# A change to a kernel

A Trainium2 kernel in raw Bass. Each change is traced through the code before it is run; then its result is given, and at the end why.

## The inputs

From the reference program:

~~~python
D_MODEL = 1024
BATCH = 1
SEQ = 256
DEPTH = 2
CHUNK = 64
HEAD_DIM = 64
ROPE_THETA = 10000.0
NORM_EPS = 1e-6
A_GROUPS = 4
A_WIDTH = A_GROUPS * HEAD_DIM
A_BLOCK = 128
B_Q_HEADS = 8
B_KV_HEADS = 2
B_WINDOW = 128
B_WIN_CHUNKS = B_WINDOW // CHUNK
C_HEADS = 4
C_LATENT = 128
C_IDX_HEADS = 4
C_IDX_DIM = 64
C_TOPK_MAX = 256
C_Q_BLOCK = 128
D_GROUPS = 4
D_GROUP_DIM = 64
D_WIDTH = D_GROUPS * D_GROUP_DIM
D_POOL_SIZES = (2, 4, 8, 16)
N_BRANCH = 4
FFN_HIDDEN = ((-(-8 * D_MODEL // 3) + 255) // 256) * 256
IN_SIZES = (
    2 * A_WIDTH,
    B_Q_HEADS * HEAD_DIM,
    B_KV_HEADS * HEAD_DIM,
    B_KV_HEADS * HEAD_DIM,
    C_HEADS * HEAD_DIM,
    C_LATENT,
    C_IDX_HEADS * C_IDX_DIM,
    C_IDX_DIM,
    C_IDX_HEADS,
    D_WIDTH,
    N_BRANCH * D_MODEL,
)
IN_WIDTH = int(sum(IN_SIZES))
kernel_name = 'hybrid_gated_streaming_block'
~~~

The reference program's inputs, by name, type and shape:

~~~text
x: float32 [1, 256, 1024]
positions: int32 [1, 256]
norm_mix: float32 [2, 1024]
w_in: float32 [2, 1024, 6340]
a_v_gain: float32 [2, 256]
a_w_spatial: float32 [2, 4, 128, 128]
a_b_spatial: float32 [2, 4, 128]
a_w_out: float32 [2, 256, 1024]
b_q_gain: float32 [2, 64]
b_k_gain: float32 [2, 64]
b_sinks: float32 [2, 8]
b_w_out: float32 [2, 512, 1024]
c_q_gain: float32 [2, 64]
c_k_gain: float32 [2, 64]
c_latent_gain: float32 [2, 128]
c_w_uk: float32 [2, 128, 64]
c_w_uv: float32 [2, 128, 64]
c_w_out: float32 [2, 256, 1024]
d_w_group: float32 [2, 4, 64, 64]
d_scale: float32 [2, 256]
d_w_out: float32 [2, 256, 1024]
w_o: float32 [2, 1024, 1024]
norm_ffn: float32 [2, 1024]
w_gate_up: float32 [2, 1024, 5632]
w_down: float32 [2, 2816, 1024]
~~~

## The kernel

This version passes the check below. Parts that the changes do not touch are left out, as marked.

~~~python
from contextlib import ExitStack
import numpy as np
import concourse.bass as bass
from concourse import mybir
F32 = mybir.dt.float32
F32R = mybir.dt.float32r
I32 = mybir.dt.int32
ALU = mybir.AluOpType
ACT = mybir.ActivationFunctionType
AX_X = mybir.AxisListType.X
P = 128
D_MODEL = 1024
SEQ = 256
DEPTH = 2
CHUNK = 64
HD = 64
# ... lines 17 to 23 left out
TB = SEQ // P
KT = D_MODEL // P
C_ZA, C_BQ, C_BK, C_BV, C_CQ, C_LAT, C_IQ, C_IK, C_IW, C_ZD, C_ZG = (
    0, 512, 1024, 1152, 1280, 1536, 1664, 1920, 1984, 1988, 2244)
IN_WIDTH = C_ZG + 4 * D_MODEL
N = 512
PIECES = 4
FC = 256
NF = FFN // FC
SCALE = HD ** -0.5
# ... lines 34 to 38 left out
PROJ = [("idx", C_LAT, C_ZD - C_LAT), ("kv", C_BK, N), ("bq", C_BQ, N), ("za", C_ZA, N), ("zd", C_ZD, 256)]
# ... lines 40 to 42 left out
def plan_units():
# ... lines 44 to 47 left out
    for j, (name, _, _) in enumerate(PROJ):
        add(("proj", name), [("in", PROJ[j][1], PROJ[j][2], h) for h in range(2)])
# ... lines 50 to 67 left out
UNITS, FIRST = plan_units()
NU = len(UNITS)
RING = 5
assert NU % RING == 0
SLOT = []
for kind, _, _, k in UNITS:
    SLOT.append(SLOT[-1] if kind == "half" and k == 1 else len(set(SLOT)))
# ... lines 75 to 78 left out
ATTN = [("B", 0, 0), ("B", 0, 1), ("B", 1, 0), ("B", 1, 1), ("C", 0, 0), ("C", 0, 1)]
def turned_blocks(i):
    return 1 if ATTN[i][0] == "B" else ATTN[i][2] + 1
def main_uses():
# ... lines 83 to 85 left out
        for tb in range(TB):
            uses.append(((*name, tb), 2 * pair + tb))
        pair = 1 - pair
    for name, _, _ in PROJ:
        chunk(("proj", name))
# ... lines 91 to 106 left out
def mixer_uses():
    def turned(stage):
        return [((stage, tb, h), (2 + h) if tb == 0 else h) for tb in range(TB) for h in range(2)]
    uses = turned("hT")
# ... lines 111 to 115 left out
    for i, (m, _, tb) in enumerate(ATTN):
# ... lines 117 to 126 left out
        for tb in range(TB):
# ... lines 128 to 132 left out
    for name, bank in uses:
# ... lines 134 to 150 left out
HALVED = 2
# ... lines 152 to 155 left out
    def __init__(self, sem, per_layer, early=0):
        self.sem, self.per_layer, self.early = sem, per_layer, early
    def nth(self, l, n):
        return self.sem, l * self.per_layer + (n + self.early)
def trunk_kernel(nc, x, positions, norm_mix, w_in, a_v_gain, a_w_spatial, a_b_spatial, a_w_out,
# ... lines 161 to 164 left out
    with ExitStack() as ctx:
        def sb(name, shape, dt=F32):
            return ctx.enter_context(nc.sbuf_tensor(name, shape, dt))
        def sem(name):
            return ctx.enter_context(nc.semaphore(name))
        ring_at = -(-nc.sbuf_base // 32) * 32
        w_lo = sb("w_lo", [P, RING, PIECES, N], F32R)
        w_raw = nc.alloc_sbuf_tensor_at("w_raw", [P, RING, PIECES, N], F32, offset=ring_at)
        w_hi = sb("w_hi", [P, RING, PIECES, N], F32R)
        xs = sb("xs", [P, TB, D_MODEL])
        act_hi = sb("act_hi", [P, KT, SEQ], F32R)
        act_lo = sb("act_lo", [P, KT, SEQ], F32R)
# ... lines 177 to 225 left out
        g_mix = sb("g_mix", [P, KT])
# ... lines 227 to 236 left out
        big = ctx.enter_context(nc.psum_tensor("big", [P, 4, N], F32))
        mix = ctx.enter_context(nc.psum_tensor("mix", [P, 4, N], F32))
# ... lines 239 to 243 left out
            return early[-1]
        landed = [signal(f"landed{s}", 16 * sum(dmas_of(u) for u in UNITS[s::RING])) for s in range(RING)]
        gain_in = signal("gain_in", 16)
        params_in = signal("params_in", 16 * N_PARAMS)
        late_params_in = signal("late_params_in", 16 * N_LATE_PARAMS)
        x_in = [[sem(f"x_in{tb}{h}") for h in range(2)] for tb in range(TB)]
        pos_in = sem("pos_in")
        mid_in = signal("mid_in", 32)
        hi_ready = sem("hi_ready")
# ... lines 253 to 258 stand in the diff
        place_free = signal("place_free", NU)
        main_full = [signal(f"main_full{b}", MAIN_PER[b]) for b in range(4)]
        main_drained = [signal_from_1(f"main_drained{b}", MAIN_PER[b]) for b in range(4)]
        mix_full = [signal(f"mix_full{b}", MIX_PER[b]) for b in range(4)]
        mix_drained = [signal_from_1(f"mix_drained{b}", MIX_PER[b]) for b in range(4)]
        squares = {n: signal(f"squares_{n}", 1 if n[0] in "KQ" else 2) for n in NORMS}
        ms_ready = signal("ms_ready", len(NORMS))
        rstd_ready = signal("rstd_ready", len(NORMS))
        scales_ready = signal("scales_ready", 2)
        act_hi_ready = signal("act_hi_ready", 12)
# ... lines 269 to 294 left out
        alone_dve, alone_pe, alone_sp, alone_act = (sem(f"alone_{e}") for e in ("dve", "pe", "sp", "act"))
        def main_bank(*use):
            return MAIN[use][0]
        def mix_bank(*use):
            return MIX[use][0]
# ... lines 300 to 308 left out
        def mix_is_full(l, *use):
            bank, n = MIX[use]
            return mix_full[bank].nth(l, n + 1)
# ... lines 312 to 314 left out
        def mix_is_free(l, *use):
            bank, n = MIX[use]
            return mix_drained[bank].nth(l, n)
        def unit_landed(l, u):
            s = u % RING
            return landed[s].nth(l, 16 * sum(dmas_of(q) for q in UNITS[s:u + 1:RING]))
        def parts_split(l, u, half=1):
            n = l * NU + u + 1
            return n + min(n, HALVED) - (1 - half)
        def high_part(l, u, half=1):
            return (hi_ready if half else first_high), l * NU + u + 1
        def low_part(l, u, half=1):
            return lo_ready, parts_split(l, u, half)
        def gained_low(l, stage, tb, h):
            n = 2 * h + tb if (l, stage) == (0, "hT") else 2 * tb + h
            return act_lo_ready.nth(l, (0 if stage == "hT" else 4) + n + 1)
        def halves_of(l, u):
            return [(0, 0, 2), (1, 2, 4)] if l * NU + u < HALVED else [(1, 0, unit_pieces(u))]
        def unit_pieces(u):
            return PIECES // 2 if UNITS[u][0] == "half" else PIECES
        def unit_cols(u):
            return UNITS[u][2] if UNITS[u][0] == "in" else N
        def splits_in(l, slot):
            if slot >= SLOTS - 2:
                return [(l + 1, slot - SLOTS + 2)] if l + 1 < DEPTH else []
            if slot == AT["wo", 0] + 1:
# ... lines 341 to 343 left out
        def arrived(u):
            return w_raw[:, u % RING, 0:unit_pieces(u), 0:unit_cols(u)]
# ... lines 346 to 349 left out
        def tok(tb):
            return slice(tb * P, (tb + 1) * P)
        def keys(tb):
            return P * (tb + 1)
        def mask_cols(tb):
            return slice(0, P) if tb == 0 else slice(P, P + SEQ)
# ... lines 356 to 383 left out
        def _(sp):
            def load_positions():
                sp.dma_start(pos_i[:], positions[0].rearrange("(t p) -> p t", p=P),
                             allow_slow_non_contiguous=True).then_inc(pos_in, 16)
            def load_tokens(tb, h):
                cols = slice(h * N, (h + 1) * N)
                sp.dma_start(xs[:, tb, cols], x[0, tok(tb), cols]).then_inc(x_in[tb][h], 16)
            def load_unit(l, u):
                kind, a, b, h = UNITS[u]
                s = u % RING
# ... lines 394 to 410 stand in the diff
                    sp.dma_start(dst.rearrange("p (k c) n -> p k (c n)", k=2),
                                 w_out[a][l].rearrange("(k p) n -> p k n", p=P)).then_inc(landed[s].sem, 16)
                elif kind == "half":
                    sp.dma_start(dst[:, 0:2], w_out[a][l, h * P:(h + 1) * P, :].rearrange("p (c n) -> p c n", c=2)
                                 ).then_inc(landed[s].sem, 16)
                elif kind == "out4":
                    sp.dma_start(dst, w_out[a][l, :, b * N:(b + 1) * N].rearrange("(k p) n -> p k n", p=P)
                                 ).then_inc(landed[s].sem, 16)
                elif kind == "wo":
                    sp.dma_start(dst, w_o[l, rows, a * N:(a + 1) * N].rearrange("(k p) n -> p k n", p=P)
                                 ).then_inc(landed[s].sem, 16)
                elif kind == "gu":
                    for half in range(2):
                        c0 = half * FFN + a * FC
                        sp.dma_start(dst[:, :, half * FC:(half + 1) * FC],
                                     w_gate_up[l, rows, c0:c0 + FC].rearrange("(k p) n -> p k n", p=P)
                                     ).then_inc(landed[s].sem, 16)
                else:
                    sp.dma_start(dst.rearrange("p (k c) n -> p k (c n)", k=2),
                                 w_down[l, a * FC:(a + 1) * FC, :].rearrange("(k p) n -> p k n", p=P)
                                 ).then_inc(landed[s].sem, 16)
            def load_gain(l):
                if l == 0:
                    sp.dma_start(gain_rows, norm_mix[0].rearrange("(k p) -> k p", p=P)).then_inc(gain_in.sem, 16)
                    return
                sp.wait_ge(*act_lo_ready.nth(l - 1, 4))
                sp.dma_start(g_mix[:], norm_mix[l].rearrange("(k p) -> p k", p=P),
                             allow_slow_non_contiguous=True).then_inc(gain_in.sem, 16)
            def load_params(l):
# ... lines 440 to 449 left out
                for dst, src in params:
                    sp.dma_start(dst, src, allow_slow_non_contiguous=True).then_inc(params_in.sem, 16)
            def load_late_params(l):
# ... lines 453 to 458 left out
                    (s_grp[:], d_scale[l].rearrange("(a p) -> p a", p=P)),
                    (b_sp[:], a_b_spatial[l].rearrange("g i -> i g")),
                    (g_ffn[:], norm_ffn[l].rearrange("(k p) -> p k", p=P)),
                )
                assert len(params) == N_LATE_PARAMS
                for dst, src in params:
                    sp.dma_start(dst, src, allow_slow_non_contiguous=True).then_inc(late_params_in.sem, 16)
            def load_middle(l):
                sp.wait_ge(*main_is_drained(l, "proj", "kv", 1))
                sp.dma_start(v_mid[0:CHUNK], v_b[CHUNK:P, 0]).then_inc(mid_in.sem, 16)
# ... lines 469 to 478 stand in the diff
                    load_unit(l, u)
                    if (l, u) == (0, RING):
                        load_params(0)
                    if (l, u) == (0, RING + 2):
                        load_late_params(0)
                    if u == FIRST["gate", "A", 1] and l + 1 < DEPTH:
                        load_gain(l + 1)
                    if u == FIRST["gate", "A", 0] + 2:
                        load_middle(l)
            for tb in range(TB):
                for c in range(2):
                    sp.wait_ge(*main_drained[main_bank("dn", c, tb)].nth(DEPTH, 0))
                    cols = slice(c * N, (c + 1) * N)
                    sp.dma_start(out[0, tok(tb), cols], xs[:, tb, cols]).then_inc(stored, 16)
            sp.wait_ge(stored, 2 * TB * 16)
        @block.gpsimd
        def _(pool):
# ... lines 496 to 578 left out
                    if (l, name) == (0, "mix"):
                        averages_of_pools()
                    else:
                        power(l, name)
        @block.scalar
        def _(act):
            def tables():
                act.wait_ge(const_angles, ANGLE_STEPS)
                nc.scalar.activation(sin_t[:, :, 1, :], reduced[:, 0], ACT.Sin).then_inc(const_sin, 1)
                nc.scalar.activation(cos_t[:, :, 0, :], reduced[:, 1], ACT.Sin).then_inc(const_sin, 1)
# ... lines 589 to 594 stand in the diff
                        act.wait_ge(*unit_landed(l, u))
                        nc.scalar.activation(high(u)[:, a:b], arrived(u)[:, a:b], ACT.Copy).then_inc(hi_ready, 1)
            def sum_squares(name, col, src, dst):
                nc.scalar.activation(dst, src, ACT.Square, accum_out=ss[:, NORMS.index(name), col:col + 1]
                                     ).then_inc(squares[name].sem, 1)
            def x_squares(l, name, tb):
                if name == "ffn":
                    for c in range(2):
                        act.wait_ge(*main_is_drained(l, "wo", c, tb))
                else:
                    for h in range(2):
                        act.wait_ge(x_in[tb][h], 16)
                    for c in range(2):
                        act.wait_ge(*main_drained[main_bank("dn", c, tb)].nth(l, 0))
                spare = gates[:, tb] if (l, name) == (0, "mix") else (logits, probs)[tb][:]
# ... lines 610 to 618 stand in the diff
            def high_gained(l, stage, tb, halves=range(2)):
                for h in halves:
                    act.wait_ge(*mix_is_drained(l, stage, tb, h))
                    nc.scalar.activation(act_hi[:, 4 * h:4 * h + 4, tok(tb)], by4(sq[:, h, :]), ACT.Copy
                                         ).then_inc(act_hi_ready.sem, 1)
            def high_merged(l, tb):
                for h in range(2):
                    act.wait_ge(*mix_is_full(l, "mT", tb, h))
                    nc.scalar.activation(act_hi[:, 4 * h:4 * h + 4, tok(tb)],
                                         by4(mix[:, mix_bank("mT", tb, h), :]), ACT.Copy, scale=0.5
                                         ).then_inc(act_hi_ready.sem, 1)
            def project_out(l, name, tb):
                bank = main_bank("proj", name, tb)
                z = big[:, bank, :]
                r = rstd[:, NORMS.index("mix"), tb:tb + 1]
                drained = main_drained[bank].sem
                act.wait_ge(*main_is_full(l, "proj", name, tb))
                if name == "idx":
                    if tb == 0:
                        act.wait_ge(*rstd_ready.nth(l, NORMS.index("mix") + 1))
                    nc.scalar.activation(lat[:, tb, :], z[:, 0:P], ACT.Copy, scale=r)
                    nc.scalar.activation(heads_a[:, tb, 0:5, :],
                                         z[:, P:P + 5 * HD].rearrange("p (h d) -> p h d", d=HD), ACT.Copy,
                                         scale=r)
                    nc.scalar.activation(idx_w[:, tb, :], z[:, P + 5 * HD:P + 5 * HD + 4], ACT.Copy, scale=r
                                         ).then_inc(drained, 1)
                    act.wait_ge(*main_is_drained(l, "proj", name, tb))
                    sum_squares("lat", tb, lat[:, tb, :], junk[:, tok(tb)])
                elif name == "kv":
                    nc.scalar.activation(heads_b[:, tb, 0:2, :],
                                         z[:, 0:P].rearrange("p (h d) -> p h d", d=HD), ACT.Copy, scale=r)
                    nc.scalar.activation(v_b[:, tb, :], z[:, P:2 * P], ACT.Copy, scale=r)
                    nc.scalar.activation(heads_b[:, tb, 2:6, :],
                                         z[:, 2 * P:4 * P].rearrange("p (h d) -> p h d", d=HD), ACT.Copy,
                                         scale=r).then_inc(drained, 1)
                    act.wait_ge(*main_is_drained(l, "proj", name, tb))
# ... lines 655 to 657 left out
                elif name == "bq":
                    act.wait_ge(*mix_is_full(l, "TI", 1))
                    nc.scalar.activation(heads_a[:, tb, :, :], z.rearrange("p (h d) -> p h d", d=HD),
                                         ACT.Copy, scale=r).then_inc(drained, 1)
                    act.wait_ge(*main_is_drained(l, "proj", name, tb))
# ... lines 663 to 665 left out
                elif name == "za":
                    nc.scalar.activation(za[:, tb, :], z, ACT.Copy, scale=r).then_inc(drained, 1)
                    act.wait_ge(*main_is_drained(l, "proj", name, tb))
                    nc.scalar.activation(merged[:, tb, 0:N], za[:, tb, :], ACT.Square,
                                         scale=float(np.sqrt(GELU_A))).then_inc(za_squared.sem, 1)
                else:
                    nc.scalar.activation(zd[:, tb, :], z[:, 0:256], ACT.Copy, scale=r).then_inc(drained, 1)
            def drain(l, dst, *use, src=None, func=ACT.Copy, scale=1.0):
                act.wait_ge(*mix_is_full(l, *use))
                nc.scalar.activation(dst, mix[:, mix_bank(*use), :] if src is None else src, func, scale=scale
                                     ).then_inc(mix_drained[mix_bank(*use)].sem, 1)
            def drain_pairs(l, name, first, banks, last_cols=N):
                for k in range(banks):
                    n = last_cols if k == banks - 1 else N
                    drain(l, qk_t[:, first + 2 * k:first + 2 * k + n // SEQ, :], *((name, k) if name != "TC" else (name,)),
                          src=mix[:, mix_bank(*((name, k) if name != "TC" else (name,))), 0:n].rearrange("p (a t) -> p a t", t=SEQ))
            def gate_tanh(l, b, c, tb):
                bank = main_bank("gate", b, c, tb)
# ... lines 684 to 687 left out
                elif c == 0 and tb == 0:
                    act.wait_ge(*scales_ready.nth(l, 1))
                nc.scalar.activation(gates[:, tb, c, :], big[:, bank, :], ACT.Tanh, scale=rs_half[:, 0, tb:tb + 1]
                                     ).then_inc(main_drained[bank].sem, 1)
            def exps(l, i):
                _, _, tb = ATTN[i]
                act.wait_ge(*row_max.nth(l, i + 1))
                if i > 0:
                    act.wait_ge(*mix_is_full(l, "T", i - 1, turned_blocks(i - 1) - 1))
# ... lines 697 to 710 left out
            def y_high(l, dst, scale, *use, n=None):
                act.wait_ge(*mix_is_full(l, *use))
                src = mix[:, mix_bank(*use), :] if n is None else mix[:, mix_bank(*use), 0:n]
                return nc.scalar.activation(dst, src.rearrange("p (k t) -> p k t", k=2), ACT.Copy, scale=scale)
            def steps(l, s):
                for j, (name, _, _) in enumerate(PROJ):
# ... lines 717 to 719 left out
                if s == PE_AT["wT"]:
                    drain(l, spatial_t[:], "wT", src=by4(mix[:, mix_bank("wT"), :]))
                if s == PE_AT["latT"]:
                    drain(l, lat_t[:], "latT", src=mix[:, mix_bank("latT"), 0:SEQ])
                if s == PE_AT["TI"]:
                    drain_pairs(l, "TI", 0, 2, SEQ)
                if s == PE_AT["kv"]:
                    kv = mix[:, mix_bank("kv"), 0:2 * P].rearrange("p (t v d) -> p t v d", t=TB, v=2)
                    act.wait_ge(*mix_is_full(l, "kv"))
                    nc.scalar.activation(heads_c[:, :, 0, :], kv[:, :, 0, :], ACT.Copy)
                    drain(l, v_c[:], "kv", src=kv[:, :, 1, :])
# ... lines 731 to 734 left out
                for tb in range(TB):
                    if s == PE_AT[f"idx{tb}"]:
                        if tb == 1:
                            act.wait_ge(*indexed.nth(l, 1))
                        for odd in range(2):
                            drain(l, logits[:, odd::2, 0:keys(tb)], "idx", tb, odd,
                                  src=score_view(mix_bank("idx", tb, odd), tb), func=ACT.Relu, scale=SCALE * 0.5)
# ... lines 742 to 755 left out
                if s == PE_AT["TQ"]:
                    for kv in range(2):
                        bank = mix_bank("TQ", kv)
                        drain(l, chunked_queries(kv).rearrange("p (c a q) -> p a c q", a=2, q=CHUNK), "TQ", kv,
                              src=mix[:, bank, :].rearrange("p (a c q) -> p a c q", a=2, q=CHUNK))
# ... lines 761 to 767 left out
                if s == PE_AT["mixed"]:
                    drain(l, mixed[:], "mixed", src=mix[:, mix_bank("mixed"), :].rearrange("p (a t) -> p a t", a=2))
                if s == PE_AT["yaT"]:
                    y_high(l, y_ac_hi[:], 0.5, "yaT").then_inc(y_hi.sem, 1)
                if s == PE_AT["ydT"]:
                    for odd in range(2):
                        part = slice(HD * odd, HD * odd + HD)
                        act.wait_ge(*mix_is_full(l, "ydT", odd))
                        for a in range(2):
                            e = nc.scalar.activation(y_d_hi[part, a, :],
                                                     mix[part, mix_bank("ydT", odd), a * SEQ:(a + 1) * SEQ],
                                                     ACT.Copy, scale=s_grp[part, a:a + 1])
                    e.then_inc(y_hi.sem, 1)
                for i, (m, kv, tb) in enumerate(ATTN):
                    if s == T_AT[i]:
                        for k in range(turned_blocks(i)):
                            drain(l, probs_t[:, k], "T", i, k, src=by4(mix[:, mix_bank("T", i, k), :]))
                    if s == Y_AT[i]:
# ... lines 786 to 788 left out
                        y_high(l, hi[:, k0:k0 + 2, tok(tb)], 1.0, "Y", i, n=2 * P).then_inc(y_hi.sem, 1)
# ... lines 790 to 793 left out
                for f in range(NF):
                    if s == EVICT_AT[f]:
                        for tb in range(TB):
                            act.wait_ge(*mix_is_full(l, "hid", f, tb))
                            nc.scalar.activation(y_h_hi[:, 2 * (f % 2):2 * (f % 2) + 2, tok(tb)],
                                                 mix[:, mix_bank("hid", f, tb), 0:FC].rearrange("p (k t) -> p k t", k=2),
                                                 ACT.Copy).then_inc(hid_hi.sem, 1)
                    if s == HID_AT[f]:
                        for tb in range(TB):
                            if f == 0 and tb == 0:
                                act.wait_ge(*scales_ready.nth(l, 2))
                            act.wait_ge(*mix_is_full(l, "gu", f, tb))
                            if f >= 2:
                                act.wait_ge(*mix_is_drained(l, "gu", f - 2, tb))
                            nc.scalar.activation(gates[:, tb, 0, FC * (f % 2):FC * (f % 2) + FC],
                                                 mix[:, mix_bank("gu", f, tb), 0:FC], ACT.Tanh,
# ... lines 810 to 815 stand in the diff
                    first_gained(0, 0)
                    first_gained(1, 0)
                    split(0, 0, 1)
                    first_gained(0, 1)
                    first_gained(1, 1)
                    split(0, 1, 1)
                    x_squares(0, "mix", 0)
                for s in range(SLOTS):
                    if s in STEPS_FIRST or (l, s) == (0, 2):
                        steps(l, s)
# ... lines 826 to 847 left out
                if l + 1 < DEPTH:
                    for tb in range(TB):
                        high_gained(l + 1, "hT", tb)
                        x_squares(l + 1, "mix", tb)
        @block.vector
        def _(dve):
# ... lines 854 to 875 left out
            def gain_half(l, stage, tb, h):
                gain = g_mix if stage == "hT" else g_ffn
                dve.wait_ge(*mix_is_full(l, stage, tb, h))
                if tb == 1:
                    dve.wait_ge(*gained_low(l, stage, 0, h))
                bank = mix_bank(stage, tb, h)
                nc.vector.tensor_tensor(by4(sq[:, h, :]), by4(mix[:, bank, :]),
                                        over_tokens(gain[:, 4 * h:4 * h + 4]), ALU.mult
                                        ).then_inc(mix_drained[bank].sem, 1)
            def gain_low(l, stage, tb, h):
                dve.wait_ge(*act_hi_ready.nth(l, (0 if stage == "hT" else 8) + 2 * tb + h + 1))
                nc.vector.tensor_tensor(act_lo[:, 4 * h:4 * h + 4, tok(tb)], by4(sq[:, h, :]),
                                        act_hi[:, 4 * h:4 * h + 4, tok(tb)].bitcast(F32), ALU.subtract
                                        ).then_inc(act_lo_ready.sem, 1)
            def first_low(tb, h):
                bank = mix_bank("hT", tb, h)
                dve.wait_ge(*act_hi_ready.nth(0, 2 * h + tb + 1))
                for j in range(4):
                    k = 4 * h + j
                    ins = nc.vector.scalar_tensor_tensor(
                        out=act_lo[:, k, tok(tb)], in0=mix[:, bank, j * P:(j + 1) * P], scalar=g_mix[:, k:k + 1],
                        in1=act_hi[:, k, tok(tb)].bitcast(F32), op0=ALU.mult, op1=ALU.subtract)
                ins.then_inc(act_lo_ready.sem, 1)
                dve.wait_ge(*gained_low(0, "hT", tb, h)).then_inc(mix_drained[bank].sem, 1)
            def split_high(u):
                dve.wait_ge(first_in[u], 16)
                nc.vector.tensor_copy(high(u)[:, 0:2], arrived(u)[:, 0:2]).then_inc(first_high, 1)
            def gained(l, stage, tb):
                for h in range(2):
                    gain_half(l, stage, tb, h)
                for h in range(2):
                    gain_low(l, stage, tb, h)
            def averages_centred():
                dve.wait_ge(const_pool, POOL_CONSTS)
# ... lines 910 to 912 left out
            def merged_low(l, tb):
                for h in range(2):
                    bank = mix_bank("mT", tb, h)
                    dve.wait_ge(*act_hi_ready.nth(l, 4 + 2 * tb + h + 1))
                    nc.vector.scalar_tensor_tensor(out=act_lo[:, 4 * h:4 * h + 4, tok(tb)], in0=by4(mix[:, bank, :]),
                                                   scalar=0.5, in1=act_hi[:, 4 * h:4 * h + 4, tok(tb)].bitcast(F32),
                                                   op0=ALU.mult, op1=ALU.subtract
                                                   ).then_inc(mix_drained[bank].sem, 1)
            def mean_square(l, name, src, width):
                nc.vector.tensor_scalar(ms[:, NORMS.index(name), 0:NORM_WIDTH[name]], src, 1.0 / width, EPS,
# ... lines 923 to 941 left out
            def norm_heads(l, name, tile, tb, gains):
# ... lines 943 to 946 left out
                for h0, h1, g in gains:
                    last = nc.vector.tensor_tensor(tile[:, tb, h0:h1], tile[:, tb, h0:h1],
                                                   g_head[:, g:g + 1, :].to_broadcast([P, h1 - h0, HD]), ALU.mult)
                step(l, last)
            def rope(l, kind, tile, out_tile, tb, heads, places, last):
# ... lines 952 to 959 left out
                for n, (h0, h1, copies, at) in enumerate(places):
                    for k in range(copies):
                        dst = out_tile[:, tb, at + k:at + k + copies * (h1 - h0 - 1) + 1:copies, :]
                        ins = nc.vector.tensor_tensor(dst, tile[:, tb, h0:h1], rope_t[:, h0:h1], ALU.add)
                if last:
                    ins.then_inc(roped[kind].sem, 1)
                    dve.wait_ge(*roped[kind].nth(l, 1))
# ... lines 967 to 983 left out
            def top_k(l, tb, rounds):
                acc = mask_c[:, mask_cols(tb)]
                for _ in rounds:
# ... lines 987 to 1008 left out
            def gated(l):
                dve.wait_ge(*mix_is_full(l, "spatial"))
                bank = mix_bank("spatial")
                for g in range(A_GROUPS):
                    cols = slice(g * HD, (g + 1) * HD)
# ... lines 1014 to 1018 left out
            def softmax_in(l, i):
                m, kv, tb = ATTN[i]
                for odd in range(2):
                    dve.wait_ge(*mix_is_full(l, "S", i, odd))
# ... lines 1023 to 1069 left out
            def merge(l, b, c, tb):
                bank = main_bank("out", b, c, tb)
                dst = merged[:, tb, c * N:(c + 1) * N]
                dve.wait_ge(*main_is_full(l, "out", b, c, tb))
                dve.wait_ge(*main_is_drained(l, "gate", b, c, tb))
                t = dst if b == BRANCHES[0] else gates[:, tb, c, :]
                nc.vector.scalar_tensor_tensor(out=t, in0=gates[:, tb, c, :], scalar=1.0, in1=big[:, bank, :],
# ... lines 1077 to 1082 left out
                nc.vector.tensor_tensor(dst, dst, t, ALU.add).then_inc(main_drained[bank].sem, 1)
            merges = [0]
            def add_residual(l, *use):
                _, c, tb = use
                bank = main_bank(*use)
                dst = xs[:, tb, c * N:(c + 1) * N]
                dve.wait_ge(*main_is_full(l, *use))
                nc.vector.tensor_tensor(dst, big[:, bank, :], dst, ALU.add).then_inc(main_drained[bank].sem, 1)
            def hidden(l, f, tb):
                bank = mix_bank("gu", f, tb)
                cols = slice(FC * (f % 2), FC * (f % 2) + FC)
                h = gates[:, tb, 1, cols]
                dve.wait_ge(*ffn_tanh.nth(l, 2 * f + tb + 1))
                if f >= 2:
                    dve.wait_ge(*mix_is_full(l, "hid", f - 2, tb))
# ... lines 1098 to 1101 left out
            def hidden_low(l, f, tb):
                bank = mix_bank("hid", f, tb)
                k = slice(2 * (f % 2), 2 * (f % 2) + 2)
                dve.wait_ge(*hid_hi.nth(l, 2 * f + tb + 1))
                nc.vector.tensor_tensor(y_h_lo[:, k, tok(tb)], mix[:, bank, 0:FC].rearrange("p (k t) -> p k t", k=2),
                                        y_h_hi[:, k, tok(tb)].bitcast(F32), ALU.subtract
                                        ).then_inc(mix_drained[bank].sem, 1)
            def steps(l, s):
# ... lines 1110 to 1126 left out
                for tb in range(TB):
                    if s == 2 + tb + (1 if l == 0 else 0):
                        if l == 0:
                            dve.wait_ge(const_sin, 4)
                        dve.wait_ge(*main_is_drained(l, "proj", "idx", tb))
# ... lines 1132 to 1148 left out
                if s == 12:
# ... lines 1150 to 1157 left out
                    dve.wait_ge(*mix_is_full(l, "TQ", 1))
# ... lines 1159 to 1175 left out
                if s == PE_AT["ydT"]:
                    dve.wait_ge(*y_hi.nth(l, 2))
                    for odd in range(2):
                        part = slice(HD * odd, HD * odd + HD)
# ... lines 1180 to 1194 left out
                for i, (m, kv, tb) in enumerate(ATTN):
                    if s == Y_AT[i]:
                        k0 = 2 * kv if m == "B" else 0
                        hi, lo = Y[m]
                        y_low(l, 3 + i, hi[:, k0:k0 + 2, tok(tb)], lo[:, k0:k0 + 2, tok(tb)], 1.0, "Y", i, cols=2 * P)
# ... lines 1200 to 1228 left out
            for l in range(DEPTH):
                count[0] = merges[0] = 0
                if l == 0:
                    dve.wait_ge(gain_turned, 1)
                    nc.vector.tensor_copy(g_mix[:], big[:, 2, 0:KT]).then_inc(gain_placed, 1)
# ... lines 1234 to 1273 left out
                for tb in range(TB):
                    for c in range(2):
                        add_residual(l, "dn", c, tb)
                    if l + 1 < DEPTH:
                        gained(l + 1, "hT", tb)
        @block.tensor
        def _(pe):
            def segment(l, use, parts, tb, hi, lo, releases, first=True, last=True, needs=()):
                bank = main_bank(*use) if use in MAIN else None
                if bank is not None:
                    dst, full = big[:, bank, :], main_full[bank].sem
                    if first:
                        pe.wait_ge(*main_is_free(l, *use))
                else:
                    bank = mix_bank(*use)
                    dst, full = mix[:, bank, :], mix_full[bank].sem
# ... lines 1290 to 1292 left out
                for n, (u, piece, k) in enumerate(parts):
# ... lines 1294 to 1300 left out
                    xh, xl = hi[:, k, tok(tb)], lo[:, k, tok(tb)]
                    wh, wl = w_hi[:, u % RING, piece, 0:w], w_lo[:, u % RING, piece, 0:w]
                    end = last and n == len(parts) - 1
                    ins = nc.tensor.matmul(dst[:, 0:w], xh, wh, start=first and n == 0, stop=False)
                    if n == 0 and -1 in releases:
                        ins.then_inc(place_free.sem, 1)
                    nc.tensor.matmul(dst[:, 0:w], xh, wl, start=False, stop=False)
                    ins = nc.tensor.matmul(dst[:, 0:w], xl, wh, start=False, stop=end)
                    if end:
                        ins.then_inc(full, 1)
                    elif n in releases:
                        ins.then_inc(place_free.sem, 1)
            def first_products(half, kind):
                bank = main_bank("proj", PROJ[0][0], 0)
                _, a, b = halves_of(0, 0)[half]
                if kind == 0:
                    if half == 0:
                        pe.wait_ge(*main_is_free(0, "proj", PROJ[0][0], 0))
                        pe.wait_ge(*act_hi_ready.nth(0, 1))
                    pe.wait_ge(*high_part(0, 0, half))
                elif kind == 1:
                    pe.wait_ge(*low_part(0, 0, half))
                elif half == 0:
                    pe.wait_ge(*gained_low(0, "hT", 0, 0))
                for k in range(a, b):
                    nc.tensor.matmul(big[:, bank, 0:unit_cols(0)], (act_lo if kind == 2 else act_hi)[:, k, tok(0)],
                                     (w_lo if kind == 1 else w_hi)[:, 0, k, 0:unit_cols(0)],
                                     start=kind == 0 and k == 0, stop=False)
            def turn(l, stage, tb, halves=range(2)):
                src = merged if stage == "mT" else xs
                for h in halves:
                    bank = mix_bank(stage, tb, h)
                    if stage == "hT":
                        pe.wait_ge(x_in[tb][h], 16)
                    if stage == "mT":
                        pe.wait_ge(*main_is_drained(l, "out", BRANCHES[-1], h, tb))
                    elif stage == "h2T":
                        pe.wait_ge(*main_is_drained(l, "wo", h, tb))
                    else:
                        pe.wait_ge(*main_drained[main_bank("dn", h, tb)].nth(l, 0))
                    pe.wait_ge(*mix_is_free(l, stage, tb, h))
                    for j in range(4):
# ... lines 1343 to 1348 stand in the diff
                    use = (name, k) if name != "TC" else (name,)
                    bank = mix_bank(*use)
                    pe.wait_ge(*mix_is_free(l, *use))
                    for p in range(2 * k, min(2 * k + 2, pairs)):
                        for tb in range(TB):
                            ins = nc.tensor.transpose(
                                mix[:, bank, (p % 2) * SEQ + tb * P:(p % 2) * SEQ + (tb + 1) * P],
                                tile[:, tb, 2 * p:2 * p + 2, :].rearrange("p h d -> p (h d)"), ident[:])
                    ins.then_inc(mix_full[bank].sem, 1)
            def scores(l, uses, tb, q_pair, k_pair):
                for odd in range(2):
                    pe.wait_ge(*mix_is_free(l, *uses, odd))
                for a in range(2):
                    for odd in range(2):
                        bank, half = mix_bank(*uses, odd), slice(HD * odd, HD * odd + HD)
                        ins = nc.tensor.matmul(score_view(bank, tb)[:, a, :], qk_t[half, q_pair + a, tok(tb)],
# ... lines 1365 to 1367 left out
            def attention(l, s):
                for i, (m, kv, tb) in enumerate(ATTN):
                    if s == Y_AT[i]:
# ... lines 1371 to 1373 left out
                        if m == "B":
# ... lines 1375 to 1377 left out
                            for cc in range(2):
                                n, cols = chunk_keys(tb, cc), slice(kv * HD, (kv + 1) * HD)
                                v = v_mid[:, cols] if (tb, cc) == (1, 0) else v_b[0:n, tb, cols]
                                for odd in range(2):
                                    dst = mix[HD * odd:HD * odd + HD, bank, 0:2 * P].rearrange("p (a t) -> p a t", a=2)
                                    ins = nc.tensor.matmul(
                                        dst[:, :, cc * CHUNK:(cc + 1) * CHUNK], v,
# ... lines 1385 to 1396 left out
                for i, (m, kv, tb) in enumerate(ATTN):
                    if s == S_AT[i]:
# ... lines 1399 to 1403 left out
                        for cc in range(2):
                            c = 2 * tb + cc
                            for odd in range(2):
                                half = slice(HD * odd, HD * odd + HD)
                                bank = mix_bank("S", i, odd)
                                dst = mix[:, bank, cc * P:(cc + 1) * P].rearrange("p (d k) -> p d k", d=2)
# ... lines 1410 to 1414 left out
                                ins = nc.tensor.matmul(dst, chunked_queries(kv)[half, c * P:(c + 1) * P], window,
# ... lines 1416 to 1430 left out
            def steps(l, s):
# ... lines 1432 to 1448 left out
                if s == PE_AT["kv"]:
# ... lines 1450 to 1452 left out
                    for tb in range(TB):
                        ins = nc.tensor.matmul(mix[:, bank, tb * P:(tb + 1) * P], lat_t[:, tok(tb)],
# ... lines 1455 to 1465 left out
                if s == PE_AT["mixed"]:
# ... lines 1467 to 1469 left out
                    for tb in range(TB):
                        pe.wait_ge(*main_is_drained(l, "proj", "zd", tb))
                    pe.wait_ge(*mix_is_free(l, "mixed"))
                    for a in range(2):
                        c0 = a * SEQ
                        for odd in range(2):
                            g, part = 2 * a + odd, slice(HD * odd, HD * odd + HD)
                            nc.tensor.matmul(mix[part, bank, c0:c0 + SEQ], zd[:, 0, g * HD:(g + 1) * HD],
                                             pool_a[:, g, :], start=True, stop=False)
                        for odd in range(2):
                            g, part = 2 * a + odd, slice(HD * odd, HD * odd + HD)
# ... lines 1481 to 1483 left out
                if s == PE_AT["ydT"]:
# ... lines 1485 to 1487 left out
                    for a in range(2):
                        for odd in range(2):
                            part, bank = slice(HD * odd, HD * odd + HD), mix_bank("ydT", odd)
# ... lines 1491 to 1500 left out
                if s == PE_AT["spatial"]:
# ... lines 1502 to 1505 left out
                    for g in range(A_GROUPS):
                        dst = mix[:, bank, :].rearrange("p (t c) -> p t c", t=TB)[:, :, g * HD:(g + 1) * HD]
                        ins = nc.tensor.matmul(dst, spatial_t[:, g, :], merged[:, :, N + g * HD:N + (g + 1) * HD],
# ... lines 1509 to 1523 left out
            def chunk(l, use, unit, tb, carried):
                parts = [(unit + h, piece, 4 * h + piece) for h in range(2) for piece in range(PIECES)]
                segment(l, (*use, tb), parts, tb, act_hi, act_lo,
                        ({-1} if tb == 0 and carried else set()) | ({PIECES - 1} if tb == 1 else set()))
            pe.wait_ge(warm_in, 1)
            zeros = rope_t[:].rearrange("p h d -> p (h d)")
            def products_of_zeros(n):
                for _ in range(n):
                    nc.tensor.matmul(big[:, 3, 0:SEQ], zeros[:, 0:P], zeros[:, 0:SEQ], start=True, stop=True)
# ... lines 1533 to 1535 left out
            nc.tensor.matmul(big[:, 2, 0:KT], gain_rows, ident[0:KT, 0:KT], start=True, stop=True).then_inc(gain_turned, 1)
            for l in range(DEPTH):
                def project_first(l, block, h, pieces=range(PIECES)):
                    pe.wait_ge(*gained_low(l, "hT", block, h))
                    releases = {PIECES - 1} if (h, block) == (0, 1) else set()
                    if l > 0 and (h, block) == (0, 0):
                        releases = {-1}
                    segment(l, ("proj", PROJ[0][0], block), [(h, piece, 4 * h + piece) for piece in pieces],
                            block, act_hi, act_lo, releases, first=h == 0, last=h == 1 and PIECES - 1 in pieces)
                if l == 0:
                    turn(l, "hT", 0, [0])
                    products_of_zeros(2)
                    turn(l, "hT", 1, [0])
                    for half, kind in ((0, 0), (0, 1), (0, 2), (1, 0)):
                        first_products(half, kind)
                    for tb in range(TB):
                        turn(l, "hT", tb, [1])
                    for half, kind in ((1, 2), (1, 1)):
                        first_products(half, kind)
# ... lines 1555 to 1557 left out
                    for _, a, b in halves_of(0, 1):
                        for tb in range(TB):
                            project_first(l, tb, 1, range(a, b))
                else:
                    project_first(l, 0, 0)
                    turn(l, "hT", 1)
# ... lines 1564 to 1568 left out
                for j, (name, _, _) in enumerate(PROJ):
                    for tb in range(TB):
                        if j > 0:
                            steps(l, 2 * j + tb)
                            chunk(l, ("proj", name), 2 * j, tb, True)
                for b in BRANCHES:
# ... lines 1575 to 1580 left out
                    if OUT_K[b] == 2:
                        unit = FIRST["out", b]
                        halves = UNITS[unit][0] == "half"
# ... lines 1584 to 1586 left out
                        elif b == "D":
# ... lines 1588 to 1608 left out
                def wo(l, c, tb):
                    parts = [(u0 + 2 * c + h, piece, 4 * h + piece) for h in range(2) for piece in range(PIECES)]
                    releases = {(0, 0): {-1}, (0, 1): set(), (1, 0): {PIECES - 1}, (1, 1): {-1, PIECES - 1}}[tb, c]
                    needs = {PIECES * h: mix_is_drained(l, "mT", tb, h) for h in range(2)} if c == 0 else {}
                    segment(l, ("wo", c, tb), parts, tb, act_hi, act_lo, releases, needs=needs)
# ... lines 1614 to 1619 left out
                def gate_up(l, f, tb, halves=(0, 1)):
                    unit = FIRST["gu", f]
                    for h in halves:
                        parts = [(unit + h, piece, 4 * h + piece) for piece in range(PIECES)]
# ... lines 1624 to 1626 left out
                        if tb == 1 and h == 0:
                            releases = {PIECES - 1}
                        needs = {0: act_lo_ready.nth(l, 4 + 2 * tb + h + 1)} if f == 0 else {}
                        segment(l, ("gu", f, tb), parts, tb, act_hi, act_lo, releases, first=h == 0, last=h == 1,
# ... lines 1631 to 1670 left out
                if l + 1 < DEPTH:
                    turn(l + 1, "hT", 0)
                down(l, NF - 1, [1])
_INS = ['x', 'positions', 'norm_mix', 'w_in', 'a_v_gain', 'a_w_spatial', 'a_b_spatial', 'a_w_out',
# ... lines 1675 to 1677 left out
def kernel(**inputs):
# ... lines 1679 to 1682 left out
    for name in _INS:
        a = np.ascontiguousarray(inputs[name])
        arrays[f"in_{name}"] = a
        args.append(nc.dram_tensor(f"in_{name}", a.shape, mybir.dt.from_np(a.dtype), kind="ExternalInput").ap())
    args.append(nc.dram_tensor("out_y", (1, SEQ, D_MODEL), F32, kind="ExternalOutput").ap())
# ... lines 1688 to 1690 left out
~~~

## The check

Each version is built for the chip and then run in the instruction-level simulator with its race detector on. The run must end, and the outputs must be finite and agree with the reference within bounds. A version can fail by a data race, a semaphore race, a deadlock, NaN or inf, wrong values, a read of memory that it has not written, or a refusal by the build. The simulator fills memory that was never written with NaN and refuses most reads of bytes that still belong to an earlier tile. The race detector takes semaphore waits and drains, with what follows from them, as order. Queue order serves between TensorE's matmuls and transposes, except in the row-tile case below; on another engine it does not order a compute instruction's write after an earlier compute instruction's read, whatever the distance. It also counts as data races, when nothing orders them, two engines on one PSUM bank and 32-partition quadrant, reads included; two matmuls from different row tiles of one tiling mode into one bank and quadrant; and two Pool instructions in which different Q7 cores both read or both write the same 16 partitions, the cores being counted from each operand's start partition. A wait on an engine's compute instruction covers its earlier compute instructions. Most reads of SBUF or PSUM bytes last written under another tensor's name are refused, padding included.

## Change 1, to the kernel above

~~~diff
--- before.py
+++ after.py
@@ -253,6 +253,7 @@
         lo_ready = sem("lo_ready")
         first_in = [sem(f"first_in{u}") for u in range(HALVED)]
         first_high = sem("first_high")
+        first_turned = sem("first_turned")
         gain_turned = sem("gain_turned")
         gain_placed = sem("gain_placed")
         warm_in = sem("warm_in")
@@ -394,17 +395,7 @@
                 sp.wait_ge(*place_free.nth(l, u + 1)).then_inc(alone_sp, 1)
                 rows = slice(h * PIECES * P, (h + 1) * PIECES * P)
                 dst = w_raw[:, s]
-                if l == 0 and u < HALVED:
-                    for half, k in ((0, slice(0, 2)), (1, slice(2, 4))):
-                        sp.dma_start(dst[:, k, 0:b], w_in[l, rows, a:a + b].rearrange("(k p) n -> p k n", p=P)[:, k]
-                                     ).then_inc(first_in[u] if half == 0 else landed[s].sem, 16)
-                        if (u, half) == (0, 0):
-                            load_tokens(1, 0)
-                        elif (u, half) == (0, 1):
-                            for tb in range(TB):
-                                load_tokens(tb, 1)
-                            load_positions()
-                elif kind == "in":
+                if kind == "in":
                     sp.dma_start(dst[:, :, 0:b], w_in[l, rows, a:a + b].rearrange("(k p) n -> p k n", p=P)
                                  ).then_inc(landed[s].sem, 16)
                 elif kind == "out2":
@@ -469,10 +460,14 @@
                 sp.dma_start(v_mid[CHUNK:P], v_b[0:CHUNK, 1]).then_inc(mid_in.sem, 16)
             load_tokens(0, 0)
             load_gain(0)
+            load_tokens(1, 0)
+            for tb in range(TB):
+                load_tokens(tb, 1)
+            load_positions()
             for l in range(DEPTH):
-                load_unit(l, 0)
-                load_unit(l, 1)
                 if l > 0:
+                    load_unit(l, 0)
+                    load_unit(l, 1)
                     load_params(l)
                     load_late_params(l)
                 for u in range(2, NU):
@@ -589,6 +584,12 @@
                 act.wait_ge(const_sin, 2)
                 nc.scalar.activation(sin_t[:, :, 0, :], sin_t[:, :, 1, :], ACT.Copy, scale=-1.0).then_inc(const_sin, 1)
                 nc.scalar.activation(cos_t[:, :, 1, :], cos_t[:, :, 0, :], ACT.Copy).then_inc(const_sin, 1)
+            def load_first(u):
+                _, a, b, h = UNITS[u]
+                rows = slice(h * PIECES * P, (h + 1) * PIECES * P)
+                for half, k in ((0, slice(0, 2)), (1, slice(2, 4))):
+                    act.dma_start(w_raw[:, u, k, 0:b], w_in[0, rows, a:a + b].rearrange("(k p) n -> p k n", p=P)[:, k]
+                                  ).then_inc(first_in[u] if half == 0 else landed[u].sem, 16)
             def split(l, u, only=None):
                 for half, a, b in halves_of(l, u):
                     if only in (None, half):
@@ -610,9 +611,12 @@
                 sum_squares(name, tb, xs[:, tb, :], spare.rearrange("p h k -> p (h k)"))
             def first_gained(tb, h):
                 bank = mix_bank("hT", tb, h)
-                act.wait_ge(*mix_is_full(0, "hT", tb, h))
                 for j in range(4):
                     k = 4 * h + j
+                    if (tb, h) == (0, 0) and j < 3:
+                        act.wait_ge(first_turned, j + 1)
+                    elif j == 3 or j == 0:
+                        act.wait_ge(*mix_is_full(0, "hT", tb, h))
                     e = nc.scalar.activation(act_hi[:, k, tok(tb)], mix[:, bank, j * P:(j + 1) * P], ACT.Copy,
                                              scale=g_mix[:, k:k + 1])
                 e.then_inc(act_hi_ready.sem, 1)
@@ -810,6 +814,8 @@
                                                  scale=rs_half[:, 1, tb:tb + 1]).then_inc(ffn_tanh.sem, 1)
             for l in range(DEPTH):
                 if l == 0:
+                    for u in range(HALVED):
+                        load_first(u)
                     act.wait_ge(warm_in, 1)
                     nc.scalar.activation(act_spare[:], rope_t[:, 0, 0:1], ACT.Copy).then_inc(alone_act, 1)
                     act.wait_ge(gain_placed, 1)
@@ -1343,6 +1349,8 @@
                         k = 4 * h + j
                         ins = nc.tensor.transpose(mix[:, bank, j * P:(j + 1) * P], src[:, tb, k * P:(k + 1) * P],
                                                   ident[:])
+                        if (l, stage, tb, h) == (0, "hT", 0, 0) and j < 3:
+                            ins.then_inc(first_turned, 1)
                     ins.then_inc(mix_full[bank].sem, 1)
             def turn_pairs(l, name, first, tile, pairs):
                 for k in range((pairs + 1) // 2):
~~~

### Trace

1. The diff, hunk by hunk.
 - Semaphores: `first_turned` is declared.
 - `load_unit`: the branch for `l == 0 and u < HALVED` goes, with its split loads into `w_raw` slots 0 and 1, its increments of `first_in[u]` and `landed[s]`, and its calls of `load_tokens` and `load_positions`.
 - The sync queue: tokens (1,0), (0,1), (1,1) and the positions are loaded ahead of the loop; units 0 and 1 are loaded there only for `l > 0`.
 - Scalar: `load_first(u)` issues the split loads.
 - `first_gained`: the wait on `mix_full` at the top becomes waits per `j`; for (0,0) the first three are on `first_turned`.
 - Scalar loop: `load_first(0)` and `load_first(1)` run before the wait on `warm_in`.
 - `turn`: three transposes of (0,"hT",0,0) increment `first_turned`.

2. `load_first`, addresses and counts. `UNITS[0]` is `("in", C_LAT, 324, 0)` and `UNITS[1]` the same with h = 1, since C_ZD - C_LAT = 1988 - 1664 = 324. For u = 0, rows are 0:512, so the rearranged view is [128, 4, 324] and `[:, k]` gives two pieces. The destination `w_raw[:, 0, 0:2, 0:324]` has the same shape. Half 0 increments `first_in[0]` by 16, half 1 `landed[0]` by 16; u = 1 uses slot 1. As u is below `RING`, `landed[u]` is the old `landed[s]`. F32 goes to F32, so there is no cast, and the Trainium skill says that DMAs issued from ACT use the hardware descriptor path. Bytes and totals are as in the removed branch.

3. Waits that went with the removed branch. For l = 0, units 0 and 1 no longer pass `sp.wait_ge(*place_free.nth(l, u + 1))` and its `alone_sp` increment. Does anything have to happen before slots 0 and 1 may be filled? These are the first accesses to those slots in the printed lines. What the signal starts from sits in the omitted lines around 239, so the early value of `place_free` cannot be formed. No printed earlier user of `w_raw[:, 0]` or `w_raw[:, 1]` turns up. This stays open only on unseen lines.

4. Can later increments of `landed[0]` meet the wait meant for unit 0? The next load into slot 0 is unit 5, issued by `load_unit(0, 5)`, which first waits for `place_free` of count 6. That count grows when the tensor engine finishes with earlier units, whose products wait for `high_part` and `low_part`. `split(0, 0, 1)` on scalar waits for `unit_landed(0, 0)` before it produces the high half. The second increment therefore follows the first wait through the product chain. Half 0 has its own `first_in`, read by `split_high`. The order is kept.

5. Moved token loads. Tokens (0,0), then the gain, then (1,0), (0,1), (1,1) and the positions go out on sync with no waits before them. Each has its own `x_in[tb][h]`, raised once by 16, and `pos_in` is raised once. `turn` waits for `x_in[tb][h]`, and `x_squares` for both halves. No consumer loses its wait, and none of these loads depends on a unit, so moving them cannot stall.

6. Scalar queue order. The two `load_first` calls have no wait and precede `act.wait_ge(warm_in, 1)`. They need nothing of other engines, so no cycle forms. Unit 2 onward still comes from sync.

7. `turn` for (0,"hT",0,0). The loop runs j = 0, 1, 2, 3 with h = 0. The bank comes from `mixer_uses`: for tb = 0 it is 2 + h, so bank 2 of `mix`. Transpose j writes `mix[:, 2, j * 128:(j + 1) * 128]`, 128 columns of fp32, 512 bytes; the four together are 2048 bytes, exactly one bank, on all 128 partitions and so all four quadrants. `first_turned` becomes 1, 2, 3 on completion of j = 0, 1, 2; j = 3 raises `mix_full[2]`. No wait stands between the four transposes inside the printed loop.

8. `first_gained(0, 0)`. At j = 0 the scalar engine waits for `first_turned >= 1` and then reads `mix[:, 2, 0:128]`. At j = 1 it waits for 2, at j = 2 for 3, and at j = 3 for `mix_full`. Values: each wait is met by exactly one increment, so there is neither a deadlock nor a wrong count. Data: block j is complete when it is read, so no stale block is taken.

9. Question: is the read of block 0 ordered against the writes of blocks 1, 2 and 3? After `first_turned` is 1, the tensor engine goes straight on to transpose 1 in the same bank, with nothing that waits for scalar. The read at j = 0 covers bank 2, partitions 0 to 127; transpose 1 writes bank 2, partitions 0 to 127, at columns 128:256. The scalar read is ordered after transpose 0 only, and transpose 1 waits for no scalar read. The same holds for read 1 against transposes 2 and 3, and read 2 against transpose 3.

10. Do disjoint columns save it? The Trainium skill's PSUM page states that a tensor write and a scalar read in one bank and quadrant collide whatever the address, and that the rule is to guard by bank and quadrant, not by address. The check counts such a pair as a data race when nothing orders them. Before the change `act.wait_ge(*mix_is_full(0, "hT", tb, h))` stood ahead of all four reads, and `mix_full` is raised by the last transpose, so that wait had closed the pair. It is gone for j = 0, 1 and 2 of (0,0).

11. The remaining blocks. For (1,0), (0,1) and (1,1), j = 0 waits for `mix_full` and j = 3 repeats it, so these are guarded as before. `first_low(0, 0)` on vector waits for `act_hi_ready`, raised after the scalar read at j = 3, which had waited for `mix_full`; it follows all four transposes.

12. Weighing. The loads moved to the scalar queue and the token loads hold up on the printed lines, with only the start of `place_free` unseen. The faulty access is the scalar read of `mix` bank 2 after `first_turned` of 1, unordered against transposes 1 to 3 in the same bank and quadrants. It needs no particular schedule, since the order is missing from the program itself, and it comes near the start of layer 0. The forecast is a data race by PSUM bank conflict.

Verdict before the run: it fails with a data race (chance of passing: 4 in 100).

### Result

The version failed with a data race.

~~~text
PsumBankConflict: PSUM bank conflict (core 0): Activation READ(mix) and the earlier PE WRITE(mix) both use PSUM bank 6, partitions 0-31, and nothing orders them: the earlier instruction is PE instruction #8 and engine Activation is only synchronized with PE instructions through #5.
Prior Instruction I-3310 :  PE Matmult out=[dt.float32@mix_set+1408:[[2048, 128], [1, 128]]] in=[dt.float32@ident_set:[[128, 128], [1, 128]], dt.float32@xs_set+384:[[2048, 128], [1, 128]]] start_tensor_calc=True stop_tensor_calc=True is_transpose=True tile_size=(128, 128) tile_position=(0, 0)  update:S[mix_full2]++1
Current Instruction I-591 : ACT Activation wait:S[first_turned]>=1 out=[dt.float32r@act_hi_set:[[2048, 128], [1, 128]]] in=[dt.float32@mix_set+1024:[[2048, 128], [1, 128]], 0, dt.float32@g_mix_set:[[8, 128], [1, 1]], 0] func=ActivationFunctionType.Copy 
~~~

## Trying a fix

Steps 9 and 10 found this. Activation's READ(mix) at `mix_set+1024`, after `first_turned` >= 1 (PE through #5), meets the PE write at `mix_set+1408`, instruction #8, which raises `mix_full2`; both use bank 6. All four reads need the `mix_full` wait first.

~~~diff
--- before.py
+++ after.py
@@ -254,5 +254,4 @@
         first_in = [sem(f"first_in{u}") for u in range(HALVED)]
         first_high = sem("first_high")
-        first_turned = sem("first_turned")
         gain_turned = sem("gain_turned")
         gain_placed = sem("gain_placed")
@@ -612,10 +611,7 @@
             def first_gained(tb, h):
                 bank = mix_bank("hT", tb, h)
+                act.wait_ge(*mix_is_full(0, "hT", tb, h))
                 for j in range(4):
                     k = 4 * h + j
-                    if (tb, h) == (0, 0) and j < 3:
-                        act.wait_ge(first_turned, j + 1)
-                    elif j == 3 or j == 0:
-                        act.wait_ge(*mix_is_full(0, "hT", tb, h))
                     e = nc.scalar.activation(act_hi[:, k, tok(tb)], mix[:, bank, j * P:(j + 1) * P], ACT.Copy,
                                              scale=g_mix[:, k:k + 1])
@@ -1350,6 +1346,4 @@
                         ins = nc.tensor.transpose(mix[:, bank, j * P:(j + 1) * P], src[:, tb, k * P:(k + 1) * P],
                                                   ident[:])
-                        if (l, stage, tb, h) == (0, "hT", 0, 0) and j < 3:
-                            ins.then_inc(first_turned, 1)
                     ins.then_inc(mix_full[bank].sem, 1)
             def turn_pairs(l, name, first, tile, pairs):
~~~

The wait for `mix_full` puts all four transposes before the first scalar read of the bank, as in the passing kernel, and `first_turned` no longer has any user. The moved loads stay: `load_first` keeps its counts on `first_in` and `landed`, and the token loads keep their semaphores. The remaining risk is that the dropped `place_free` waits for units 0 and 1 mattered through unprinted lines, or that an order once given by the sync queue is missing. Both look unlikely. Chance of passing: 88 in 100.

The patched version passed the check.

The run confirms that the message is gone and that the moved loads hold; the patched version was not run on a chip. The patch cures the fault, but gives up the change's early start of the reads of blocks 0 to 2. "All four reads need the `mix_full` wait first" holds only while the four blocks share a bank: later blocks in a second bank, in `turn`, `first_gained` and `first_low`, could keep that start, if a bank is free at that point, which rests partly on left-out lines.

## Why change 1 failed

The bank rule decides the case: the Trainium skill's PSUM page says a tensor write and a scalar read in one bank and quadrant collide whatever the columns. The old wait on `mix_is_full` ahead of j = 0 had ordered all four transposes before any read.

A chip would be exposed too: the same page says such a collision raises `PSUM_COLLISION` and colliding reads mostly get wrong data. Whether these two overlap on a chip is not run.

The trace in hindsight. Step 9 decided it, by asking whether the read of block 0 is ordered against the later transposes; step 10 supplied the bank rule and named the lost wait. Both hold.

Step 2 is false in its width: it takes `C_LAT` as 1664, which is `C_IQ`. `C_LAT` is 1536, so units 0 and 1 are 1988 - 1536 = 452 columns wide, not 324, and the view is [128, 4, 452]. Source and destination still match and 452 fits in `N` = 512, so the verdict does not depend on it.

Step 4 rested partly on left-out lines: "`place_free` of count 6" is u + 1 with the early value taken as 0, although step 3 had said that value cannot be formed. Step 3's doubt, whether slots 0 and 1 may be filled without the old `place_free` wait, is settled for the check: the patched version leaves `load_first` and the moved loads untouched, and it passed.

To carry over. When a wait for the last write of a PSUM bank is split into waits per block, check whether later blocks are still being written into the same bank and quadrants while another engine reads an earlier one; disjoint columns do not separate them.
